# A change to a kernel

A Trainium2 kernel in Tile for eight cores. Each change is traced through the code before it is run; then its result is given, and at the end why.

## The inputs

From the reference program:

~~~python
D_MODEL = 1024
BATCH = 1
SEQ = 4096
DEPTH = 1
CHUNK = 64
Q_BLOCK = 128
FOX_HEADS = 8
FOX_HEAD_DIM = 64
FOX_WIDTH = FOX_HEADS * FOX_HEAD_DIM
RET_HEADS = 4
RET_HEAD_DIM = 128
RET_WIDTH = RET_HEADS * RET_HEAD_DIM
D_MIX = FOX_WIDTH + RET_WIDTH
SPLIT_SIZES = [FOX_WIDTH, FOX_WIDTH, FOX_WIDTH, FOX_WIDTH, FOX_HEADS, RET_WIDTH, RET_WIDTH, RET_WIDTH, RET_WIDTH]
D_IN = sum(SPLIT_SIZES)
ROPE_BASE = 10000.0
NORM_EPS = 1e-6
GN_EPS = 1e-5
kernel_name = "hybrid_fox_retention_block"
_drawn_inputs = setup_float32
def setup_float32(seed: int = 0) -> dict:
    key = jax.random.key(0)
    kx, kg1, kin, kfb, kout, kg2 = jax.random.split(key, 6)
    x = jax.random.normal(kx, (BATCH, SEQ, D_MODEL), jnp.float32)
    pre_norm_gain = 1.0 + 0.02 * jax.random.normal(kg1, (DEPTH, D_MODEL), jnp.float32)
    w_in = jax.random.normal(kin, (DEPTH, D_MODEL, D_IN), jnp.float32) * (D_MODEL ** -0.5)
    fox_forget_bias = jnp.linspace(1.0, 6.0, FOX_HEADS, dtype=jnp.float32)[None, :] + 0.01 * jax.random.normal(kfb, (DEPTH, FOX_HEADS), jnp.float32)
    w_out = jax.random.normal(kout, (DEPTH, D_MIX, D_MODEL), jnp.float32) * (D_MIX ** -0.5)
    post_norm_gain = 1.0 + 0.02 * jax.random.normal(kg2, (DEPTH, D_MODEL), jnp.float32)
    return {"x": x, "pre_norm_gain": pre_norm_gain, "w_in": w_in, "fox_forget_bias": fox_forget_bias, "w_out": w_out, "post_norm_gain": post_norm_gain}
def setup_float32(seed=0):
    import zlib
    import numpy as np
    out = dict(_drawn_inputs(seed))
    spreads = {}
    factors = {}
    for name, (base, spread) in spreads.items():
        noise = np.random.default_rng([zlib.crc32(name.encode()), seed]).standard_normal(out[name].shape)
        drawn = base * np.exp(spread * noise) if base else spread * noise
        out[name] = __import__('jax').numpy.asarray(drawn.astype(out[name].dtype))
    for name, factor in factors.items():
        out[name] = (out[name] * factor).astype(out[name].dtype)
    return out
def setup_inputs():
    return {k: jnp.asarray(v).astype(jnp.bfloat16) for k, v in setup_float32(0).items()}
~~~

## The kernel

This version passes the check below.

~~~python
import numpy as np
import ml_dtypes
import concourse.bass as bass
import concourse.tile as tile
from concourse import mybir
from concourse.libnrt import (
    PhysicalAddress,
    crosses_d2d,
    get_dma_mask_from_physical,
    logical_to_physical_core_id,
)
from concourse.kernels.custom_comms.mesh import (
    tile_mesh_allgather_device,
    tile_mesh_alltoall_device,
)
BF = mybir.dt.bfloat16
F32 = mybir.dt.float32
ACT = mybir.ActivationFunctionType
ALU = mybir.AluOpType
AX = mybir.AxisListType
GROUPS = [list(range(8))]
NP_BF = ml_dtypes.bfloat16
AXES = ("core_a", "core_b", "hbm")
VW = 68
def input_shard_spec():
    return {"x": (None, AXES, None)}
def _tables():
    lg = np.log1p(-np.exp(np.linspace(np.log(1.0 / 32), np.log(1.0 / 512), 4)))
    inv = 1.0 / (10000.0 ** (np.arange(64) / 64.0))
    ang = np.arange(4096)[:, None] * inv[None, :]
    cos, sin = np.cos(ang), np.sin(ang)
    rope = np.stack([cos, -sin, sin], 1).reshape(8, 4, 128, 3, 64).transpose(0, 2, 1, 3, 4)
    rope = np.ascontiguousarray(rope.reshape(8, 128, 768)).astype(NP_BF)
    i = np.arange(128)
    sc = 128.0 ** -0.5
    dec = np.zeros((128, 4, 4, 128))
    for h in range(4):
        for d in range(4):
            m = np.exp(lg[h] * np.abs(128 * d + i[None, :] - i[:, None]))
            if d == 0:
                m = m * ((i[:, None] // 64) <= (i[None, :] // 64))
            dec[:, h, d, :] = m * sc
    dec = dec.reshape(128, 2048).astype(NP_BF)
    loc = np.arange(512)
    qdec = np.exp(lg[:, None] * (loc[None, :] + 1.0))
    qdec = np.broadcast_to(qdec.reshape(1, 2048), (128, 2048)).astype(NP_BF)
    kdec = np.exp(lg[None, None, :] * (511.0 - (np.arange(4)[None, :, None] * 128 + i[:, None, None]))) * sc
    kdec = kdec.reshape(128, 16).astype(np.float32)
    wst = np.zeros((8, 8, 4))
    for r in range(8):
        for s in range(r):
            wst[r, s] = np.exp(lg * 512.0 * (r - 1 - s))
    wst = np.broadcast_to(wst.reshape(8, 1, 32), (8, 128, 32)).astype(np.float32)
    tri = (i[:, None] <= i[None, :]).astype(NP_BF)
    ident = np.eye(128).astype(NP_BF)
    neg = np.where(i[:, None] > i[None, :], -1e30, 0.0).astype(NP_BF)
    ones = np.ones((128, 128)).astype(NP_BF)
    blk = np.zeros((128, 2))
    blk[:64, 0] = 1
    blk[64:, 1] = 1
    cst = np.concatenate([tri, ident, neg, ones, blk.astype(NP_BF)], axis=1)
    return rope, dec, np.ascontiguousarray(qdec), kdec, np.ascontiguousarray(wst), cst
def kernel(tc, ins, outs):
    nc = tc.nc
    out = outs[0]
    rope_np, dec_np, qdec_np, kdec_np, wst_np, cst_np = _tables()
    rope_d = nc.inline_tensor(rope_np, name="ropetab")
    dec_d = nc.inline_tensor(dec_np, name="dectab")
    qdec_d = nc.inline_tensor(qdec_np, name="qdectab")
    kdec_d = nc.inline_tensor(kdec_np, name="kdectab")
    wst_d = nc.inline_tensor(wst_np, name="wsttab")
    cst_d = nc.inline_tensor(cst_np, name="csttab")
    x = ins["x"][0]
    w_in = ins["w_in"][0].rearrange("(k p) c -> p k c", p=128)
    w_out = ins["w_out"][0].rearrange("(k p) c -> p k c", p=128)
    pid = nc.sync.partition_id()
    from contextlib import ExitStack
    with ExitStack() as es:
        cp = es.enter_context(tc.sbuf_pool(name="const", bufs=1))
        wk = es.enter_context(tc.sbuf_pool(name="work", bufs=2))
        pp = es.enter_context(tc.sbuf_pool(name="pt", bufs=3))
        ps_s = es.enter_context(tc.psum_pool(name="ps_s", bufs=2))
        ps_a = es.enter_context(tc.psum_pool(name="ps_a", bufs=1))
        ps_g = es.enter_context(tc.psum_pool(name="ps_g", bufs=2))
        def T(name, shape, dt=BF, tag="", bufs=None):
            return cp.tile(shape, dt, name=name, tag=tag or name, bufs=bufs)
        xin = T("xin", [128, 4, 1024])
        cst = T("cst", [128, 514])
        g1b = T("g1b", [128, 1024])
        nc.scalar.dma_start(out=cst[:, 0:256], in_=cst_d[:, 0:256])
        for t in range(4):
            nc.sync.dma_start(out=xin[:, t, :], in_=x[t * 128:(t + 1) * 128, :])
        nc.scalar.dma_start(out=g1b[:], in_=ins["pre_norm_gain"][0:1, :].broadcast_to([128, 1024]))
        nc.scalar.dma_start(out=cst[:, 256:514], in_=cst_d[:, 256:514])
        tri, ident, neg, ones = cst[:, 0:128], cst[:, 128:256], cst[:, 256:384], cst[:, 384:512]
        def wload(name, c0, n, eng):
            t = T(name, [128, 8, n], tag="w" if n == 512 else "", bufs=4 if n == 512 else None)
            for k in ((0, 4), (4, 8)) if name == "wfv" else ((0, 8),):
                eng.dma_start(out=t[:, k[0]:k[1]], in_=w_in[:, k[0]:k[1], c0:c0 + n])
            return t
        wfv = wload("wfv", 1024, 512, nc.sync)
        wff = wload("wff", 2048, 8, nc.gpsimd)
        fbb = T("fbb", [128, 8])
        nc.gpsimd.dma_start(out=fbb[:], in_=ins["fox_forget_bias"][0:1, :].broadcast_to([128, 8]))
        wfk = wload("wfk", 512, 512, nc.sync)
        wfq = wload("wfq", 0, 512, nc.sync)
        wrk = wload("wrk", 2568, 512, nc.sync)
        rope = T("rope", [128, 4, 3, 64])
        nc.sync.dma_start(out=rope[:], in_=rope_d[bass.ds(pid, 1)].rearrange("o p (t c d) -> p (o t) c d", t=4, c=3))
        kdec = T("kdec", [128, 4, 4], F32)
        nc.sync.dma_start(out=kdec[:], in_=kdec_d[:, :].rearrange("p (t h) -> p t h", t=4))
        wst = T("wst", [128, 8, 4], F32)
        nc.sync.dma_start(out=wst[:], in_=wst_d[bass.ds(pid, 1)].rearrange("o p (r h) -> p (o r) h", r=8))
        wrv = wload("wrv", 3080, 512, nc.sync)
        wrq = wload("wrq", 2056, 512, nc.sync)
        dec = T("dec", [128, 4, 512])
        nc.sync.dma_start(out=dec[:], in_=dec_d[:, :].rearrange("p (h c) -> p h c", h=4))
        qdec = T("qdec", [128, 4, 512])
        nc.sync.dma_start(out=qdec[:], in_=qdec_d[:, :].rearrange("p (h c) -> p h c", h=4))
        wfz = wload("wfz", 1536, 512, nc.sync)
        wrz = wload("wrz", 3592, 512, nc.sync)
        wo = T("wo", [128, 8, 1024])
        nc.sync.dma_start(out=wo[:], in_=w_out)
        g2b = T("g2b", [128, 1024])
        nc.sync.dma_start(out=g2b[:], in_=ins["post_norm_gain"][0:1, :].broadcast_to([128, 1024]))
        mhalf = T("mhalf", [128, 16], F32)
        nc.vector.memset(mhalf[:], -0.5)
        def rsqrt(o, i, n):
            nc.gpsimd.tensor_tensor(out=o, in0=i, in1=mhalf[:, 0:n], op=ALU.pow)
        ENG = mybir.EngineType
        I32 = mybir.dt.int32
        LIMIT = 60.0
        from collections import deque
        from itertools import chain
        es.enter_context(tc.manual_schedule(engines={ENG.PE, ENG.Activation, ENG.DVE, ENG.Pool}))
        xT = T("xT", [128, 8, 512])
        KT = T("KT", [128, 8, 512])
        QT = T("QT", [128, 8, 512])
        nc.gpsimd.memset(QT[64:128].rearrange("p r c -> p (r c)").bitcast(F32), 0.0)
        v_send = T("v_send", [128, 8, 4, VW], tag="vsz")
        one32 = T("one32", [128, 32], F32)
        nc.vector.memset(one32[:], 1.0)
        pf = ps_a.tile([128, 4, 8], F32, name="acc0")
        warm = T("warm", [128, 1], F32)
        nc.scalar.activation(warm[:], one32[:, 0:1], ACT.Square)
        ring = {"wide": True, "n": 0}
        def gtile(shape, dt=F32):
            ring["n"] += 1
            if ring["wide"] and ring["n"] % 2:
                return ps_s.tile(shape, dt, name="st")
            return ps_g.tile(shape, dt, name="g")
        def proj_mm(p, w, t, ks=range(8)):
            for k in ks:
                nc.tensor.matmul(p[:], lhsT=xT[:, k, t * 128:(t + 1) * 128], rhs=w[:, k, :], start=(k == 0), stop=(k == 7))
        def proj_nat(w, t):
            p = gtile([128, 512], F32)
            proj_mm(p, w, t)
            return p
        def norm_stat(t):
            ssq = wk.tile([128, 1], F32, name="ssq", bufs=4)
            if t != 1:
                sq = wk.tile([128, 1024], BF, name="y")
                nc.scalar.activation(sq[:], xin[:, t, :], ACT.Square, accum_out=ssq[:])
            else:
                sqv = wk.tile([128, 1024], BF, name="y")
                nc.vector.scalar_tensor_tensor(out=sqv[:], in0=xin[:, t, :], scalar=1.0, in1=xin[:, t, :], op0=ALU.mult, op1=ALU.mult, accum_out=ssq[:])
            return ssq
        def norm_rstd(ssq):
            ms = wk.tile([128, 1], F32, name="ms", bufs=4)
            nc.vector.tensor_scalar(ms[:], ssq[:], 1.0 / 1024, 1e-6, op0=ALU.mult, op1=ALU.add)
            rstd = wk.tile([128, 1], F32, name="rstd", bufs=4)
            rsqrt(rstd[:], ms[:], 1)
            return rstd
        def norm_scale(t, rstd):
            xs = wk.tile([128, 1024], BF, name="xs")
            nc.vector.scalar_tensor_tensor(out=xs[:], in0=xin[:, t, :], scalar=rstd[:], in1=g1b[:], op0=ALU.mult, op1=ALU.mult)
            return xs
        def norm_tr(t, xs):
            pt = gtile([128, 8, 128], BF)
            for k in range(8):
                nc.tensor.transpose(pt[:, k, :], xs[:, k * 128:(k + 1) * 128], ident)
            nc.scalar.copy(out=xT[:, :, t * 128:(t + 1) * 128], in_=pt[:])
        def v_tile(t):
            for k in range(8):
                nc.tensor.matmul(pf[:, t, :], lhsT=xT[:, k, t * 128:(t + 1) * 128], rhs=wff[:, k, :], start=(k == 0), stop=(k == 7), skip_group_check=True)
            p = proj_nat(wfv, t)
            nc.vector.tensor_copy(out=v_send[:, :, t, 0:64], in_=p[:].rearrange("p (h d) -> p h d", h=8))
        sqs = [norm_stat(t) for t in (0, 1, 2, 3)]
        rstds = [norm_rstd(q) for q in sqs[:2]]
        xs0 = norm_scale(0, rstds[0])
        xs1 = norm_scale(1, rstds[1])
        rstds += [norm_rstd(q) for q in sqs[2:]]
        norm_tr(0, xs0)
        norm_tr(1, xs1)
        xs2 = norm_scale(2, rstds[2])
        v_tile(0)
        norm_tr(2, xs2)
        xs3 = norm_scale(3, rstds[3])
        norm_tr(3, xs3)
        nc.gpsimd.memset(v_send[:, :, :, 64:VW], 2.0)
        nc.gpsimd.memset(KT[64:128].rearrange("p r c -> p (r c)").bitcast(F32), 0.0)
        nc.gpsimd.memset(KT[64:66, :, :], 1.0)
        for t in range(1, 4):
            v_tile(t)
        fl = T("fl", [128, 4, 8], F32)
        nc.vector.tensor_tensor(out=fl[:], in0=pf[:], in1=fbb[:].unsqueeze(1).broadcast_to([128, 4, 8]), op=ALU.add)
        fa = T("fa", [128, 32], F32)
        flf = fl[:].rearrange("p t h -> p (t h)")
        nc.scalar.activation(fa[:], flf, ACT.Abs)
        fe = T("fe", [128, 32], F32)
        nc.scalar.activation(fe[:], fa[:], ACT.Exp, scale=-1.0)
        fln = T("fln", [128, 32], F32)
        nc.scalar.activation(fln[:], fe[:], ACT.Ln, bias=1.0)
        logf = T("logf", [128, 4, 8], F32)
        nc.vector.scalar_tensor_tensor(out=logf[:].rearrange("p t h -> p (t h)"), in0=flf, scalar=0.0, in1=fln[:], op0=ALU.min, op1=ALU.subtract)
        lf_th = logf[:].rearrange("p t h -> p h t")
        nc.vector.tensor_copy(out=v_send[:, :, :, 65], in_=lf_th)
        nc.vector.tensor_tensor(out=v_send[:, :, :, 66], in0=lf_th, in1=v_send[:, :, :, 65], op=ALU.subtract)
        Vr = T("Vr", [128, 32, VW])
        tile_mesh_alltoall_device(tc, Vr[:].rearrange("p (r t) c -> p r (t c)", r=8), v_send[:].rearrange("p r t c -> p r (t c)"), replica_groups=GROUPS)
        for which, w in ((1, wfk), (0, wfq)):
            qk_send = T(f"qk_send{which}", [64, 8, 512], tag="big", bufs=2)
            for m in range(4):
                p = gtile([128, 512], F32)
                for k in range(8):
                    nc.tensor.matmul(p[:], lhsT=w[:, k, m * 128:(m + 1) * 128], rhs=xT[:, k, :], start=(k == 0), stop=(k == 7))
                sc = 1.0 if which else 0.125
                nc.scalar.activation(qk_send[:, 2 * m, :], p[0:64, :], ACT.Copy, scale=sc)
                nc.vector.tensor_scalar(qk_send[:, 2 * m + 1, :], p[64:128, :], sc, None, op0=ALU.mult)
            tile_mesh_alltoall_device(tc, (KT if which else QT)[0:64], qk_send[:], replica_groups=GROUPS)
        qT = T("qT", [128, 4, 512])
        kT = T("kT", [128, 4, 512])
        kd = T("kd", [128, 4, 512], tag="kdz")
        rv = T("rv", [128, 4, 512])
        def rope_mul(which, t, p):
            pb = wk.tile([128, 4, 2, 64], BF, name="pb", tag="th")
            nc.scalar.copy(out=pb[:].rearrange("p h c d -> p (h c d)"), in_=p[:])
            a = wk.tile([128, 4, 2, 64], BF, name="rota")
            bb = wk.tile([128, 4, 2, 64], BF, name="rotb")
            nc.vector.tensor_tensor(out=a[:].rearrange("p h c d -> p (h c) d"), in0=pb[:].rearrange("p h c d -> p (h c) d"), in1=rope[:, t, 0:1, :].broadcast_to([128, 8, 64]), op=ALU.mult)
            for c in range(2):
                nc.vector.tensor_tensor(out=bb[:, :, c, :], in0=pb[:, :, 1 - c, :], in1=rope[:, t, 1 + c:2 + c, :].broadcast_to([128, 4, 64]), op=ALU.mult)
            rot = wk.tile([128, 512], BF, name="rot")
            nc.vector.tensor_tensor(out=rot[:], in0=a[:].rearrange("p h c d -> p (h c d)"), in1=bb[:].rearrange("p h c d -> p (h c d)"), op=ALU.add)
            if which:
                for h in range(4):
                    nc.vector.tensor_scalar(kd[:, t, h * 128:(h + 1) * 128], rot[:, h * 128:(h + 1) * 128], kdec[:, t, h:h + 1], None, op0=ALU.mult)
            return rot
        def ret_tr(which, t, rot, eng):
            pt = gtile([128, 4, 128], BF)
            for h in range(4):
                nc.tensor.transpose(pt[:, h, :], rot[:, h * 128:(h + 1) * 128], ident)
            dst = (kT if which else qT)[:, :, t * 128:(t + 1) * 128]
            if eng == "act":
                nc.scalar.copy(out=dst, in_=pt[:])
            else:
                nc.vector.tensor_copy(out=dst, in_=pt[:])
        pn = ps_a.tile([128, 3, 32], F32, name="acc0")
        hl = T("hl", [128, 2, 32])
        rows = T("rows", [64, 128])
        negc = T("negc", [128, 32], F32)
        cg = T("cg", [128, 32], F32)
        def c_mm():
            pc = gtile([128, 2, 32], F32)
            for a, m in ((0, tri), (1, ones)):
                for c in (65, 66):
                    nc.tensor.matmul(pc[:, a, :], lhsT=m, rhs=Vr[:, :, c], start=(c == 65), stop=(c == 66), skip_group_check=True)
            cc = T("cc", [128, 2, 32], F32)
            nc.vector.tensor_copy(out=cc[:], in_=pc[:])
            incl = T("incl", [128, 32], F32)
            nc.vector.tensor_tensor_scan(out=incl[:], data0=one32[:], data1=cc[:, 1, :], initial=0.0, op0=ALU.mult, op1=ALU.add)
            nc.vector.tensor_tensor(out=cg[:], in0=incl[:], in1=cc[:, 1, :], op=ALU.subtract)
            nc.vector.tensor_tensor(out=cg[:], in0=cg[:], in1=cc[:, 0, :], op=ALU.add)
            nc.vector.tensor_scalar(negc[:], cg[:], -1.0, None, op0=ALU.mult)
        def qk_prod(r):
            prod = wk.tile([64, 2, 512], BF, name="xs")
            nc.vector.tensor_tensor(out=prod[:], in0=QT[0:64, r:r + 2, :], in1=KT[0:64, r:r + 2, :], op=ALU.mult)
            return prod
        def qk_norm_mm(col, r, prod):
            for i in range(8):
                nc.tensor.matmul(pn[:, col, 4 * r + i:4 * r + i + 1], lhsT=prod[:, i // 4, (i % 4) * 128:(i % 4 + 1) * 128], rhs=ones[0:64, 0:1], start=True, stop=True, skip_group_check=True)
        def r_rows():
            rr = T("rr", [128, 32], F32)
            nc.vector.tensor_tensor(out=rr[:], in0=cg[:], in1=pn[:, 0, :], op=ALU.subtract)
            nc.vector.tensor_copy(out=hl[:, 0, :], in_=rr[:])
            nc.vector.tensor_tensor(out=hl[:, 1, :], in0=rr[:], in1=hl[:, 0, :], op=ALU.subtract)
        def r_put(dst):
            pr = gtile([64, 128], BF)
            nc.tensor.transpose(pr[:], hl[:].rearrange("p a j -> p (a j)"), ident)
            nc.vector.tensor_copy(out=rows[:], in_=pr[:])
            for a in range(2):
                nc.sync.dma_start(
                    out=dst[64 + a:65 + a].rearrange("o r (t i) -> o (r t) i", t=4),
                    in_=rows[32 * a:32 * a + 32, :])
        e_all = T("e_all", [128, 8, 512], tag="w", bufs=4)
        def sq_piece(i):
            src = (KT if i < 4 else QT)[0:64, 2 * (i % 4):2 * (i % 4) + 2, :]
            t = wk.tile([64, 2, 512], BF, name="sqp", tag="y")
            nc.scalar.activation(t[:], src, ACT.Square)
            return t
        def sq_mm(i, t):
            qk_norm_mm(2 if i < 4 else 1, 2 * (i % 4), t)
        prev = None
        sqt = {}
        for t in range(4):
            p = proj_nat(wrk, t)
            if t == 3:
                sq_mm(1, sqt.pop(1))
            rot = rope_mul(1, t, p)
            if t > 1:
                sqt[2 * t - 4] = sq_piece(2 * t - 4)
            if prev is not None:
                ret_tr(1, t - 1, prev, "dve")
            prev = rot
            p = proj_nat(wrv, t)
            if t > 1:
                sq_mm(2 * t - 4, sqt.pop(2 * t - 4))
            nc.scalar.copy(out=rv[:, t, :], in_=p[:])
            if t > 1:
                sqt[2 * t - 3] = sq_piece(2 * t - 3)
        pe = ps_a.tile([128, 4, 128], F32, name="acc1")
        def e_mm():
            for h in range(4):
                for t in range(4):
                    nc.tensor.matmul(pe[:, h, :], lhsT=kd[:, t, h * 128:(h + 1) * 128], rhs=rv[:, t, h * 128:(h + 1) * 128], start=(t == 0), stop=(t == 3), skip_group_check=True)
            e_send = T("e_send", [128, 512])
            nc.scalar.copy(out=e_send[:], in_=pe[:].rearrange("p h d -> p (h d)"))
            tile_mesh_allgather_device(tc, e_all[:], e_send[:], "R p f -> S p R f", replica_groups=GROUPS)
        p = proj_nat(wrq, 0)
        sq_mm(3, sqt.pop(3))
        ret_tr(1, 3, prev, "act")
        e_mm()
        rot = rope_mul(0, 0, p)
        sqt[4], sqt[5] = sq_piece(4), sq_piece(5)
        c_mm()
        pr0 = qk_prod(0)
        pr2 = qk_prod(2)
        p = proj_nat(wrq, 1)
        ret_tr(0, 0, rot, "act")
        sq_mm(4, sqt.pop(4))
        sq_mm(5, sqt.pop(5))
        sqt[6], sqt[7] = sq_piece(6), sq_piece(7)
        qk_norm_mm(0, 0, pr0)
        qk_norm_mm(0, 2, pr2)
        pr4 = qk_prod(4)
        pr6 = qk_prod(6)
        rot = rope_mul(0, 1, p)
        p = proj_nat(wrq, 2)
        qk_norm_mm(0, 4, pr4)
        qk_norm_mm(0, 6, pr6)
        sq_mm(6, sqt.pop(6))
        sq_mm(7, sqt.pop(7))
        r_rows()
        nm = T("nm", [128, 2])
        nc.vector.tensor_reduce(out=nm[:], in_=pn[:, 1:3, :], op=ALU.max, axis=AX.X)
        ret_tr(0, 1, rot, "act")
        rot = rope_mul(0, 2, p)
        r_put(QT)
        p = proj_nat(wrq, 3)
        pm = gtile([1, 2, 128], F32)
        for c in range(2):
            nc.tensor.matmul(pm[:, c, :], lhsT=nm[:, c:c + 1], rhs=ident, start=True, stop=True, skip_group_check=True)
        mm = T("mm", [1, 4], F32)
        nc.vector.tensor_reduce(out=mm[:, 0:2], in_=pm[:], op=ALU.max, axis=AX.X)
        nc.vector.tensor_tensor(out=mm[:, 2:3], in0=mm[:, 0:1], in1=mm[:, 1:2], op=ALU.mult)
        unsafe = T("unsafe", [1, 1], I32)
        nc.vector.tensor_scalar(unsafe[:], mm[:, 2:3], (0.5 * LIMIT) ** 2, None, op0=ALU.is_gt)
        ret_tr(0, 2, rot, "act")
        rot3 = rope_mul(0, 3, p)
        def true_max():
            nc.vector.tensor_copy(out=hl[:, 0, :], in_=negc[:])
            nc.vector.tensor_tensor(out=hl[:, 1, :], in0=negc[:], in1=hl[:, 0, :], op=ALU.subtract)
            r_put(KT)
            nc.vector.memset(QT[64:66], 1.0)
            rr = T("rrm", [128, 32], F32)
            qf, kf = QT[:].rearrange("p r c -> p (r c)"), KT[:].rearrange("p r c -> p (r c)")
            with tc.For_i(0, 8) as r:
                m4 = wk.tile([128, 4], F32, name="m4", bufs=1)
                for t in range(4):
                    n = (t + 1) * 128
                    p = gtile([128, 512], F32)
                    nc.tensor.matmul(p[:, 0:n], lhsT=qf[:, bass.ds(r * 512 + t * 128, 128)], rhs=kf[:, bass.ds(r * 512, n)], start=True, stop=False, skip_group_check=True)
                    nc.tensor.matmul(p[:, n - 128:n], lhsT=neg, rhs=ident, start=False, stop=True, skip_group_check=True)
                    nc.vector.tensor_reduce(out=m4[:, t:t + 1], in_=p[:, 0:n], op=ALU.max, axis=AX.X)
                with tc.For_i(0, r) as rk:
                    x4 = wk.tile([128, 4], F32, name="x4", bufs=1)
                    for t in range(4):
                        p = gtile([128, 512], F32)
                        nc.tensor.matmul(p[:], lhsT=qf[:, bass.ds(r * 512 + t * 128, 128)], rhs=kf[:, bass.ds(rk * 512, 512)], start=True, stop=True)
                        nc.vector.tensor_reduce(out=x4[:, t:t + 1], in_=p[:], op=ALU.max, axis=AX.X)
                    nc.vector.tensor_tensor(out=m4[:], in0=m4[:], in1=x4[:], op=ALU.max)
                nc.vector.tensor_copy(out=rr[:, bass.ds(r * 4, 4)], in_=m4[:])
            nc.vector.tensor_scalar(rr[:], rr[:], -1.0, None, op0=ALU.mult)
            nc.vector.tensor_copy(out=hl[:, 0, :], in_=rr[:])
            nc.vector.tensor_tensor(out=hl[:, 1, :], in0=rr[:], in1=hl[:, 0, :], op=ALU.subtract)
            r_put(QT)
            nc.vector.memset(KT[64:66], 1.0)
        o_recvs = [None] * 4
        def units(b):
            us, room = [], [0, 0]
            for j in range(32):
                rj, tj = divmod(j, 4)
                rm = rj if tj <= b else rj + 1
                if rm > 7:
                    continue
                if rm < 4:
                    us.append([(j, rm, 0)])
                    continue
                n = 8 - rm
                bank = next((k for k in range(2) if room[k] >= n), None)
                if bank is None:
                    us.append([])
                    room, bank = [4, 4], 0
                c0 = 4 * bank + 4 - room[bank]
                us[-1].append((j, rm, c0 - rm))
                room[bank] -= n
            return us
        def attention(b):
            acc0 = ps_a.tile([128, 4, 65], F32, name="acc0")
            acc1 = ps_a.tile([128, 4, 65], F32, name="acc1")
            accs = (acc0, acc1)
            pend = []
            def av(unit, P):
                for j, rm, sh in unit:
                    for r in range(rm, 8):
                        c0 = (r + sh) * 128
                        nc.tensor.matmul(accs[r // 4][:, r % 4, :], lhsT=P[:, c0:c0 + 128], rhs=Vr[:, j, 0:65], start=(j == 0 and r % 4 == 0), stop=(j == 4 * r + b), skip_group_check=True)
            def qk(unit):
                st = ps_s.tile([128, 1024], F32, name="st")
                P = pp.tile([128, 1024], BF, name="P")
                for j, rm, sh in unit:
                    rj, tj = divmod(j, 4)
                    lhs = KT[:, rj, tj * 128:(tj + 1) * 128]
                    for hf in range(2):
                        r0, r1 = max(rm, 4 * hf), 4 * hf + 4
                        if r0 >= r1:
                            continue
                        diag = tj == b and r0 <= rj < r1
                        nc.tensor.matmul(st[:, (r0 + sh) * 128:(r1 + sh) * 128], lhsT=lhs, rhs=QT[:, r0:r1, b * 128:(b + 1) * 128], start=True, stop=not diag, skip_group_check=True)
                        if diag:
                            nc.tensor.matmul(st[:, (rj + sh) * 128:(rj + sh + 1) * 128], lhsT=ident, rhs=neg, start=False, stop=True, skip_group_check=True)
                for j, rm, sh in unit:
                    c0, c1 = (rm + sh) * 128, (8 + sh) * 128
                    nc.scalar.activation(P[:, c0:c1], st[:, c0:c1], ACT.Exp, bias=negc[:, j:j + 1])
                return P
            for u in units(b):
                P = qk(u)
                pend.append((u, P))
                if len(pend) > 2:
                    av(*pend.pop(0))
                n = sum(8 - rm for _, rm, _ in u)
                yield n * 102, n * 107 + 60 * len(u)
            for i, a in enumerate(pend):
                yield 600, 1000
                av(*a)
            o_send = wk.tile([128, 8, 64], BF, name="o_send")
            for hf in range(2):
                rec = wk.tile([128, 4], F32, name="rec")
                nc.vector.reciprocal(rec[:], accs[hf][:, :, 64])
                nc.vector.tensor_tensor(out=o_send[:, 4 * hf:4 * hf + 4, :], in0=accs[hf][:, :, 0:64], in1=rec[:].unsqueeze(2).broadcast_to([128, 4, 64]), op=ALU.mult)
            o_recv = T(f"o_recv{b}", [128, 8, 64])
            tile_mesh_alltoall_device(tc, o_recv[:], o_send[:], replica_groups=GROUPS)
            o_recvs[b] = o_recv
        szr = T("szr", [128, 4, 512], tag="kdz")
        szf = T("szf", [128, 4, 512], tag="vsz")
        mixT = T("mixT", [128, 8, 512], tag="w", bufs=4)
        scd = T("scd", [128, 4, 1280], tag="p12")
        soff = (0, 512, 896, 1152)
        qg = T("qg", [128, 4, 512])
        ew = e_all
        def gate(w, g, t):
            p = gtile([128, 512], F32)
            for k in (0, 2, 4):
                proj_mm(p, w, t, range(k, k + 2))
                yield ("mid", 525)
            proj_mm(p, w, t, range(6, 8))
            th = wk.tile([128, 512], BF, name="th", tag="th")
            nc.scalar.activation(th[:], p[:], ACT.Tanh, scale=0.5)
            nc.vector.scalar_tensor_tensor(out=g[:, t, :], in0=th[:], scalar=1.0, in1=p[:], op0=ALU.add, op1=ALU.mult)
            yield 525
        def to_mixT(src, e0, t):
            pt = gtile([128, 4, 128], BF)
            for h in range(4):
                nc.tensor.transpose(pt[:, h, :], src[:, h * 128:(h + 1) * 128], ident)
            nc.vector.tensor_copy(out=mixT[:, e0:e0 + 4, t * 128:(t + 1) * 128], in_=pt[:])
        def ret_out(t, res):
            p = gtile([128, 4, 128], F32)
            for h in range(4):
                for a in range(t + 1):
                    nc.tensor.matmul(p[:, h, :], lhsT=scd[:, h, soff[a] + (t - a) * 128:soff[a] + (t - a + 1) * 128], rhs=rv[:, a, h * 128:(h + 1) * 128], start=(a == 0), stop=False, skip_group_check=True)
                nc.tensor.matmul(p[:, h, :], lhsT=qg[:, h, t * 128:(t + 1) * 128], rhs=ew[:, 0, h * 128:(h + 1) * 128], start=False, stop=True, skip_group_check=True)
                if h < 3:
                    yield ("mid", (t + 2) * 66)
            oret = wk.tile([128, 4, 128], F32, name="oret")
            nc.vector.tensor_copy(out=oret[:], in_=p[:])
            yield (t + 2) * 66
            st6 = wk.tile([128, 4, 6], F32, name="st6")
            mv = wk.tile([128, 4, 2], F32, name="mv")
            for h in range(4):
                nc.vector.bn_stats(st6[:, h, :], oret[:, h, :])
            for h in range(4):
                nc.vector.bn_aggr(mv[:, h, :], st6[:, h, :])
            ve = wk.tile([128, 4], F32, name="ve")
            nc.vector.tensor_scalar(ve[:], mv[:, :, 1], 4.0, 4e-5, op0=ALU.mult, op1=ALU.add)
            rs = wk.tile([128, 4], F32, name="rs")
            rsqrt(rs[:], ve[:], 4)
            yield ("lag", 2500)
            on = wk.tile([128, 512], BF, name="on")
            for h in range(4):
                nc.vector.tensor_scalar(on[:, h * 128:(h + 1) * 128], oret[:, h, :], mv[:, h, 0:1], rs[:, h:h + 1], op0=ALU.subtract, op1=ALU.mult)
            mr = wk.tile([128, 512], BF, name="mr")
            nc.vector.tensor_tensor(out=mr[:], in0=on[:], in1=szr[:, t, :], op=ALU.mult)
            res.append(mr)
            yield 0
        ov = out[0].rearrange("(r t p) d -> t p r d", r=8, t=4)
        def gather_y(t, y, s):
            w = s.stop - s.start
            y_all = T("y_all", [128, 7, w], tag="big", bufs=2)
            with tc.collective(replica_groups=GROUPS, shared_outs=[y_all[:]], sems=2, alternate_barrier_sems=True) as cc:
                for arm in tc.SwitchCoreId([ENG.Pool, ENG.SP], n=128):
                    rank = arm.logical % 8
                    base = arm.logical - rank
                    phys = [logical_to_physical_core_id(base + r, arm.node_id_4) for r in range(8)]
                    adr = [PhysicalAddress.from_phys(p, node_id=arm.node_id_4) for p in phys]
                    mask = [get_dma_mask_from_physical(p, phys[0]) for p in phys]
                    far = [int(crosses_d2d(a.pnc, adr[0].pnc)) for a in adr]
                    if rank == 0:
                        nc.sync.dma_start(out=ov[t][:, 0, s], in_=y[:, s])
                        cc.wait_entry_barrier(synchronizes=[y_all[:]])
                        for grp in range(2):
                            cores = [r for r in range(1, 8) if far[r] == grp]
                            if not cores:
                                continue
                            runs = []
                            for r in cores:
                                if runs and runs[-1][1] == r:
                                    runs[-1][1] = r + 1
                                else:
                                    runs.append([r, r + 1])
                            cc.wait_inc(cc.sems[grp], sum(bin(mask[r]).count("1") for r in cores), acquire=[y_all[:, a - 1:e - 1] for a, e in runs])
                            for a, e in runs:
                                nc.sync.dma_start(out=ov[t][:, a:e, s], in_=y_all[:, a - 1:e - 1])
                    else:
                        cc.remote_dma(y_all[:, rank - 1, :], y[:, s], remote_sem=cc.sems[far[rank]], pid=adr[0].pnc, routing_id=adr[0].rid, dma_engine_mask=mask[rank])
        def out_tile(t):
            last = t == 3
            mf = wk.tile([128, 512], BF, name="mf", bufs=1)
            p0 = [gtile([128, 512], F32) for _ in range(2)] if last else None
            def half(p, n, es):
                for e in es:
                    nc.tensor.matmul(p[:], lhsT=mixT[:, e, t * 128:(t + 1) * 128], rhs=wo[:, e, n * 512:(n + 1) * 512], start=(e == 4), stop=(e == 3))
            if last:
                for n in range(2):
                    half(p0[n], n, (4, 5, 6, 7))
            nc.vector.tensor_tensor(out=mf[:], in0=o_recvs[t][:].rearrange("p h d -> p (h d)"), in1=szf[:, t, :], op=ALU.mult)
            if not last:
                yield ("lag", 2000)
            to_mixT(mf, 0, t)
            yield ("lag", 260 if last else 1500)
            ph = []
            ss2 = wk.tile([128, 2], F32, name="ss2")
            y = wk.tile([128, 1024], BF, name="y")
            for n in range(2):
                if last:
                    p = p0[n]
                else:
                    p = gtile([128, 512], F32)
                    for es in ((4, 5), (6, 7), (0, 1)):
                        half(p, n, es)
                        yield ("mid", 525)
                half(p, n, (0, 1, 2, 3) if last else (2, 3))
                s = slice(n * 512, (n + 1) * 512)
                nc.scalar.activation(y[:, s], p[:], ACT.Square, accum_out=ss2[:, n:n + 1])
                yt = wk.tile([128, 512], F32, name="yt")
                nc.vector.tensor_tensor(out=yt[:], in0=p[:], in1=g2b[:, s], op=ALU.mult)
                ph.append(yt)
                yield 525
            ms = wk.tile([128, 1], F32, name="ms", bufs=4)
            nc.vector.tensor_tensor(out=ms[:], in0=ss2[:, 0:1], in1=ss2[:, 1:2], op=ALU.add)
            nc.vector.tensor_scalar(ms[:], ms[:], 1.0 / 1024, 1e-6, op0=ALU.mult, op1=ALU.add)
            rstd = wk.tile([128, 1], F32, name="rstd", bufs=4)
            rsqrt(rstd[:], ms[:], 1)
            if not last:
                yield ("lag", 2500)
            for n in range(2):
                s = slice(n * 512, (n + 1) * 512)
                nc.vector.scalar_tensor_tensor(out=y[:, s], in0=ph[n][:], scalar=rstd[:], in1=xin[:, t, s], op0=ALU.mult, op1=ALU.add)
                if last:
                    gather_y(t, y, s)
            if not last:
                gather_y(t, y, slice(0, 1024))
        def scores():
            for h in range(4):
                nc.vector.tensor_tensor(out=qg[:, h], in0=qT[:, h], in1=qdec[:, h], op=ALU.mult)
                for a in range(4):
                    n = (4 - a) * 128
                    p = gtile([128, 512], F32)
                    nc.tensor.matmul(p[:, 0:n], lhsT=kT[:, h, a * 128:(a + 1) * 128], rhs=qT[:, h, a * 128:512], start=True, stop=True)
                    nc.vector.tensor_tensor(out=scd[:, h, soff[a]:soff[a] + n], in0=p[:, 0:n], in1=dec[:, h, 0:n], op=ALU.mult)
                    yield n / 1.95
        def state_in():
            for c in range(4):
                r2 = slice(2 * c, 2 * c + 2)
                nc.gpsimd.tensor_tensor(out=ew[:, r2].rearrange("p r (h d) -> p (r h) d", h=4), in0=e_all[:, r2].rearrange("p r (h d) -> p (r h) d", h=4), in1=wst[:, r2].rearrange("p r h -> p (r h)").unsqueeze(2).broadcast_to([128, 8, 128]), op=ALU.mult)
            for n in (4, 2, 1):
                nc.gpsimd.tensor_tensor(out=ew[:, 0:n, :], in0=ew[:, 0:n, :], in1=ew[:, n:2 * n, :], op=ALU.add)
        def weave(main, side):
            for d in main:
                yield d if isinstance(d, tuple) else ("mid", d)
                e = next(side, None)
                if e is not None:
                    yield ("mid", e)
            yield from side
        sched = {"now": 0.0, "budget": 0.0, "mid": None, "mixed": set()}
        main, ready = deque(), []
        def ret_task(t):
            mr = []
            yield from ret_out(t, mr)
            yield ("lag", 3500)
            to_mixT(mr[0], 4, t)
            sched["mixed"].add(t)
            yield 260
        def first_tr():
            ret_tr(0, 3, rot3, "dve")
            yield 260
        main.extend([
            gate(wrz, szr, 0),
            gate(wfz, szf, 0),
            first_tr(),
            weave(chain(gate(wrz, szr, 1), gate(wfz, szf, 1), gate(wrz, szr, 2)), scores()),
            ret_task(0),
            gate(wfz, szf, 2),
            ret_task(1),
            gate(wrz, szr, 3),
            ret_task(2),
            gate(wfz, szf, 3),
            ret_task(3),
        ])
        def pick():
            if sched["mid"]:
                return sched["mid"]
            for i, (at, task) in enumerate(ready):
                if at <= sched["now"]:
                    return ready.pop(i)[1]
            return main.popleft() if main else None
        def pump(drain=False):
            while sched["budget"] > 0 or drain:
                task = pick()
                if task is None:
                    if drain and ready:
                        sched["now"] = min(at for at, _ in ready)
                        continue
                    return
                d = next(task, None)
                sched["mid"] = None
                if d is None:
                    continue
                kind, ns = d if isinstance(d, tuple) else ("go", d)
                if kind == "lag":
                    ready.append((sched["now"] + ns, task))
                    continue
                sched["budget"] -= ns
                sched["now"] += ns
                if kind == "mid":
                    sched["mid"] = task
                else:
                    main.appendleft(task)
        RATIO = 0.55
        state_in()
        sched["budget"] = 4400.0
        pump()
        with tc.If(nc.values_load(unsafe[0:1, 0:1], min_val=0, max_val=1) > 0):
            true_max()
        ring["wide"] = False
        sent = {}
        for b in range(4):
            for pe_ns, act_ns in attention(b):
                fill = max(RATIO * pe_ns, act_ns - pe_ns)
                for t in [t for t, at in sent.items() if sched["now"] - at > 17000 and t in sched["mixed"]]:
                    del sent[t]
                    ready.insert(0, (0.0, out_tile(t)))
                sched["budget"] += fill
                sched["now"] += pe_ns
                pump()
            if b < 3:
                sent[b] = sched["now"]
        ring["wide"] = True
        for t in list(sent):
            ready.append((0.0, out_tile(t)))
        pump(drain=True)
        for _ in out_tile(3):
            pass
~~~

## The check

Each version is built for the chip and then run in the instruction-level simulator with its race detector on. The run must end, and the outputs must be finite and agree with the reference within bounds. A version can fail by a data race, a semaphore race, a deadlock, NaN or inf, wrong values, a read of memory that it has not written, or a refusal by the build. The simulator fills memory that was never written with NaN and refuses most reads of bytes that still belong to an earlier tile. Tile gives a tile its slot at its first write; tiles of one tag take their slots in the order in which the code first writes them, while other ready work may be reordered; a deadlock over slots is found when the kernel is built. The race detector takes semaphore waits and drains, with what follows from them, as order. Queue order serves between TensorE's matmuls and transposes, except in the row-tile case below; on another engine it does not order a compute instruction's write after an earlier compute instruction's read, whatever the distance. It also counts as data races, when nothing orders them, two engines on one PSUM bank and 32-partition quadrant, reads included; two matmuls from different row tiles of one tiling mode into one bank and quadrant; and two Pool instructions in which different Q7 cores both read or both write the same 16 partitions, the cores being counted from each operand's start partition. A wait on an engine's compute instruction covers its earlier compute instructions. Most reads of SBUF or PSUM bytes last written under another tensor's name are refused, padding included.

## Change 1, to the kernel above

~~~diff
--- before.py
+++ after.py
@@ -232,9 +232,11 @@
         kT = T("kT", [128, 4, 512])
         kd = T("kd", [128, 4, 512], tag="kdz")
         rv = T("rv", [128, 4, 512])
-        def rope_mul(which, t, p):
-            pb = wk.tile([128, 4, 2, 64], BF, name="pb", tag="th")
+        def rope_in(p):
+            pb = wk.tile([128, 4, 2, 64], BF, name="pb", tag="on")
             nc.scalar.copy(out=pb[:].rearrange("p h c d -> p (h c d)"), in_=p[:])
+            return pb
+        def rope_mul(which, t, pb):
             a = wk.tile([128, 4, 2, 64], BF, name="rota")
             bb = wk.tile([128, 4, 2, 64], BF, name="rotb")
             nc.vector.tensor_tensor(out=a[:].rearrange("p h c d -> p (h c) d"), in0=pb[:].rearrange("p h c d -> p (h c) d"), in1=rope[:, t, 0:1, :].broadcast_to([128, 8, 64]), op=ALU.mult)
@@ -306,7 +308,7 @@
             p = proj_nat(wrk, t)
             if t == 3:
                 sq_mm(1, sqt.pop(1))
-            rot = rope_mul(1, t, p)
+            rot = rope_mul(1, t, rope_in(p))
             if t > 1:
                 sqt[2 * t - 4] = sq_piece(2 * t - 4)
             if prev is not None:
@@ -330,7 +332,7 @@
         sq_mm(3, sqt.pop(3))
         ret_tr(1, 3, prev, "act")
         e_mm()
-        rot = rope_mul(0, 0, p)
+        rot = rope_mul(0, 0, rope_in(p))
         sqt[4], sqt[5] = sq_piece(4), sq_piece(5)
         c_mm()
         pr0 = qk_prod(0)
@@ -344,7 +346,7 @@
         qk_norm_mm(0, 2, pr2)
         pr4 = qk_prod(4)
         pr6 = qk_prod(6)
-        rot = rope_mul(0, 1, p)
+        rot = rope_mul(0, 1, rope_in(p))
         p = proj_nat(wrq, 2)
         qk_norm_mm(0, 4, pr4)
         qk_norm_mm(0, 6, pr6)
@@ -354,9 +356,9 @@
         nm = T("nm", [128, 2])
         nc.vector.tensor_reduce(out=nm[:], in_=pn[:, 1:3, :], op=ALU.max, axis=AX.X)
         ret_tr(0, 1, rot, "act")
-        rot = rope_mul(0, 2, p)
+        pb2 = rope_in(p)
+        p = proj_nat(wrq, 3)
         r_put(QT)
-        p = proj_nat(wrq, 3)
         pm = gtile([1, 2, 128], F32)
         for c in range(2):
             nc.tensor.matmul(pm[:, c, :], lhsT=nm[:, c:c + 1], rhs=ident, start=True, stop=True, skip_group_check=True)
@@ -365,8 +367,7 @@
         nc.vector.tensor_tensor(out=mm[:, 2:3], in0=mm[:, 0:1], in1=mm[:, 1:2], op=ALU.mult)
         unsafe = T("unsafe", [1, 1], I32)
         nc.vector.tensor_scalar(unsafe[:], mm[:, 2:3], (0.5 * LIMIT) ** 2, None, op0=ALU.is_gt)
-        ret_tr(0, 2, rot, "act")
-        rot3 = rope_mul(0, 3, p)
+        pb3 = rope_in(p)
         def true_max():
             nc.vector.tensor_copy(out=hl[:, 0, :], in_=negc[:])
             nc.vector.tensor_tensor(out=hl[:, 1, :], in0=negc[:], in1=hl[:, 0, :], op=ALU.subtract)
@@ -620,13 +621,15 @@
             to_mixT(mr[0], 4, t)
             sched["mixed"].add(t)
             yield 260
-        def first_tr():
-            ret_tr(0, 3, rot3, "dve")
+        def late_tr(t, pb):
+            rot = rope_mul(0, t, pb)
+            yield ("lag", 2500)
+            ret_tr(0, t, rot, "dve")
             yield 260
         main.extend([
-            gate(wrz, szr, 0),
+            late_tr(2, pb2),
+            late_tr(3, pb3),
             gate(wfz, szf, 0),
-            first_tr(),
             weave(chain(gate(wrz, szr, 1), gate(wfz, szf, 1), gate(wrz, szr, 2)), scores()),
             ret_task(0),
             gate(wfz, szf, 2),
@@ -667,8 +670,8 @@
                     main.appendleft(task)
         RATIO = 0.55
         state_in()
-        sched["budget"] = 4400.0
-        pump()
+        for _ in gate(wrz, szr, 0):
+            pass
         with tc.If(nc.values_load(unsafe[0:1, 0:1], min_val=0, max_val=1) > 0):
             true_max()
         ring["wide"] = False
~~~

### Trace

1. Hunks, in order.
 - `rope_mul` is split. `rope_in(p)` does the ACT copy from PSUM into `pb`, whose tag moves from "th" to "on" in `wk` (2 buffers). `rope_mul` takes `pb`.
 - Three calls become `rope_mul(.., rope_in(p))`: the k loop, q0 and q1; the last two take the split form.
 - For q2, `pb2 = rope_in(p)` comes first, then `proj_nat(wrq, 3)`, then `r_put(QT)`.
 - `ret_tr(0, 2, ..)` and `rope_mul(0, 3, p)` leave the straight code; `pb3 = rope_in(p)` takes their place.
 - `first_tr` becomes `late_tr(t, pb)`: rope, lag 2500, `ret_tr` by DVE. It heads `main` for t = 2 and 3.
 - `gate(wrz, szr, 0)` leaves `main`, and the 4400 ns pump before the `If` becomes a loop that runs that gate.

2. Are the two slots of "on" enough? The writers in code order are k0, k1, k2, k3, q0, q1, pb2, pb3, then `on` in `ret_out`. pb2 needs q0's slot, whose last readers are the DVE multiplies of `rope_mul(0, 0, ..)`, emitted earlier. pb3 needs q1's slot, and `rope_mul(0, 1, ..)` is emitted before `pb2`. The next user of the tag is `ret_task(0)`, which must come after both `late_tr` ropes. In `main` both stand ahead of it, and the rope part runs in each task's first `next`, before the lag. The slots are therefore free by then. Sizes agree: 4·2·64 bf16 = 512 bf16 = 1024 bytes. No growth under the shared tag.

3. Slots of "rot". q0's and q1's readers are `ret_tr(0, 0, ..)` and `ret_tr(0, 1, ..)`, both emitted before the pump. `late_tr(2)` and `late_tr(3)` hold the two slots during their lags, and no later code writes "rot". The ring closes there.

4. PSUM in the straight code. The order becomes p(q2), pt of `ret_tr(0,1)`, p(q3), `pr`, `pm`, gate p. With `wide` on they alternate between "st" and "g", two slots each. `pm` reuses the place of p(q2), released by `rope_in`; the gate tile reuses pt's, released by the ACT copy. Every reader is emitted before the writer that wants its slot, so the chain cannot close into a cycle. `rope_in` is ACT reading PSUM and writing SBUF, as it was. `r_put` now follows the projection, but `hl` is written in `r_rows` before it.

5. The serious question: does `scores()` read `qT` before `late_tr` fills columns 256:512? `scores` begins with `in0=qT[:, h]` (all 512 columns), and the dependency follows emission order, so an early emission would read unwritten bytes. The pump is worked by hand, with now = 0 and budget = 0.
 - Unit j=0, n=8: pe 816, fill 448.8; now 816. `pick` takes late_tr(2): rope, lag to 3316. Budget is unchanged, so late_tr(3): rope, lag to 3316. Then gate(wfz,0): 525; budget -76.2, now 1341, held as mid.
 - j=1, n=7: pe 714, fill 392.7: budget 316.5, now 2055; gate piece: -208.5, now 2580.
 - j=2: budget 184.2, now 3294; gate piece: -340.8, now 3819.
 - j=3: budget 51.9, now 4533; last gate piece "go": -473.1, now 5058.
 - j=4: budget -80.4, now 5772; nothing runs.
 - j=5, n=6: fill 336.6: budget 256.2, now 6384. `ready` is searched before `main`; 3316 <= 6384, so `ret_tr(0, 2, ..)`; -3.8.
 - j=6: budget 332.8; `ret_tr(0, 3, ..)`; 72.8 left. The finished tasks are popped, and only now does `weave` start.
 Both transposes precede the first `scores` step. These numbers are Python constants, so the order does not vary from run to run.

6. Narrow ring. After the `If` and up to the drain, `gtile` uses only "g", two slots. `ret_tr` in `late_tr` takes one tile, with its DVE reader emitted at once; it cannot land inside a gate because `pick` returns the mid task first. In `weave` a gate's tile is held while one score tile at a time is used. In the old version the 4400 was spent by two gates (4200) and `first_tr` (260), so `weave` already ran wholly under the narrow ring; its pattern of holds is unaltered.

7. Does deferring more work let an `out_tile` precede its `ret_task`? The loop tests `t in sched["mixed"]`, but the final `for t in list(sent)` does not. Work in `main`: 520 + 7·2100 + 2626 + 4736 = about 22580 ns. Fill: n sums 120, 128, 136, 144, at 56.1 each plus two 400s per block: about 7530, 7980, 8430, 8880, total about 32800. `ret_task(0)` ends near 12300 to 14500, late in b=1; then `out_tile(0)` takes 4200. `out_tile(1)` can enter only once tile 1 is mixed, late in b=2 or early in b=3. Even with both counted, `main` ends by about 31000 < 32800. Inside the blocks, `out_tile(2)` can run ahead of what remains only after tile 2 is mixed. `ret_task(2)` starts at 17600 of main work, at worst near 26000 with both out tiles, about a quarter into b=3; some 19000 ns of `now` remain there against about 7000 of lags and work. Tile 2 is mixed in time. `ret_task(3)`, if unfinished, is ended by `pump(drain=True)` before `out_tile(3)`.

8. Slots of `oret`, `mr`, `yt` under the moved schedule. A gate of 2100 fill advances `now` by well over 5000, more than either lag, so at most two `ret_task`s hold `oret` or `mr` together. `out_tile` starts are more than 17000 apart, so `yt` pairs do not overlap. The drain holds at most tile 2, and tile 3 follows it.

9. The earlier gate. `szr` shares "kdz" with `kd`, whose last readers are in `e_mm`, emitted before. `szf` takes the "vsz" slot after the alltoall of `v_send`, now later than before. `wrz` is loaded. `mixT` takes a "w" slot only in `ret_task(0)`, after the last `wrq` projection.

10. Across the `If`: `pb2` and `pb3` are written by ACT before it and read by DVE after it, and `true_max` writes neither "on" nor "rot". Its `gtile` parity flips (one earlier tile instead of four), yet each loop body takes four tiles, two per tag, each read at once. DVE's `qT` writes and the PE reads are ordinary tile dependencies.

11. Weighing. No read before write, slot cycle or illegal operand appears. The riskiest access is `scores` reading `qT[:, h]`; it is closed by `pick` searching `ready` before `main`, with both lags expired at now = 6384. The residual risk is the schedule arithmetic in steps 7 and 8, which has margin. The forecast is a pass.

Verdict before the run: it passes the check (chance of passing: 87 in 100).

### Result

The version deadlocked.

~~~text
concourse.bass_interp.DeadlockException: Deadlock detected!
Tile yt_2260 (needed by I-2261, InstTensorTensor from kernel.py::576) is waiting for a slot of tag 'yt' (without tag= or offset=, a tile's tag is its name) of pool 'work' (bufs=2); all of that tag's slots are held by yt_2000, yt_2088.
If the tiles on a line above must be live at the same time, raise bufs= for their tag or give some of them another tag.
Core 0, ins I-2274, InstTensorScalarPtr from kernel.py::588 deadlocked waiting for instruction I-2261, InstTensorTensor from kernel.py::576 to start in instruction I-2274
Core 0, ins I-2275, InstTensorScalarPtr from kernel.py::588 deadlocked waiting for instruction I-2274, InstTensorScalarPtr from kernel.py::588 to start in instruction I-2275
Core 0, ins I-2281, BassTileSwitchBlock from kernel.py::521 deadlocked waiting for instruction I-2274, InstTensorScalarPtr from kernel.py::588 to complete in instruction I-2281
Core 0, ins I-2281, BassTileSwitchBlock from kernel.py::521 deadlocked waiting for instruction I-2275, InstTensorScalarPtr from kernel.py::588 to complete in instruction I-2281
Core 0, ins I-2555, InstTensorTensor from kernel.py::576 deadlocked waiting for instruction I-2261, InstTensorTensor from kernel.py::576 to start in instruction I-2555
Core 0, ins I-2555, InstTensorTensor from kernel.py::576 deadlocked waiting for instruction I-2275, InstTensorScalarPtr from kernel.py::588 to start in instruction I-2555
Core 0, ins I-2569, InstTensorTensor from kernel.py::556 deadlocked waiting for instruction I-2555, InstTensorTensor from kernel.py::576 to start in instruction I-2569
Core 0, ins I-2571, InstTensorTensor from kernel.py::580 deadlocked waiting for instruction I-2569, InstTensorTensor from kernel.py::556 to start in instruction I-2571
Core 0, ins I-2572, InstTensorScalarPtr from kernel.py::581 deadlocked waiting for instruction I-2571, InstTensorTensor from kernel.py::580 to complete in instruction I-2572
[cut]
~~~

## Trying a fix

The message leaves `yt_2260` waiting while `yt_2000` and `yt_2088` hold both slots. Line 576 writes `yt`; line 588 reads it. I-2274 and I-2275, which read the held pair, were emitted after I-2261, so DVE reaches I-2261 first and stops. One `out_tile` had written both halves and yielded `("lag", 2500)`; another then ran its first half, 2100 ns kept as `mid`. I-2569, an `mf` write between I-2555 and I-2571, shows a second overlap. Moving the gate and ropes delays `ret_task(0)`; `mixed` then holds `out_tile(0)` back beyond its 17000 ns, while later tiles keep their own times, so step 8's spacing fails. A repair can admit one non-last `out_tile` at a time, in both launches. More `yt` buffers cost 2 KiB each, near the SBUF limit, and leave single-buffered `mf` exposed. The drain's launch also skips `mixed`. The message is cut after I-2572.

~~~diff
--- before.py
+++ after.py
@@ -613,5 +613,5 @@
                     yield ("mid", e)
             yield from side
-        sched = {"now": 0.0, "budget": 0.0, "mid": None, "mixed": set()}
+        sched = {"now": 0.0, "budget": 0.0, "mid": None, "mixed": set(), "out": False}
         main, ready = deque(), []
         def ret_task(t):
@@ -627,4 +627,10 @@
             ret_tr(0, t, rot, "dve")
             yield 260
+        def out_task(t):
+            while sched["out"] or t not in sched["mixed"]:
+                yield ("lag", 500)
+            sched["out"] = True
+            yield from out_tile(t)
+            sched["out"] = False
         main.extend([
             late_tr(2, pb2),
@@ -682,5 +688,5 @@
                 for t in [t for t, at in sent.items() if sched["now"] - at > 17000 and t in sched["mixed"]]:
                     del sent[t]
-                    ready.insert(0, (0.0, out_tile(t)))
+                    ready.insert(0, (0.0, out_task(t)))
                 sched["budget"] += fill
                 sched["now"] += pe_ns
@@ -690,5 +696,5 @@
         ring["wide"] = True
         for t in list(sent):
-            ready.append((0.0, out_tile(t)))
+            ready.append((0.0, out_task(t)))
         pump(drain=True)
         for _ in out_tile(3):
~~~

`out` stays set across every lag of a tile, so both line 588 reads are emitted before the next tile's first `yt`; the same holds for `mf` and `y`. Waiting tasks hold no tile, and the drain moves `now` to the earliest lag, so polling ends. Tile 3 runs after the drain. No buffer is added. The remaining risk is a hidden slot cycle among `oret`, `on` and `mr` under the moved schedule, which a hand estimate of the task order does not show. Chance of passing: 84 in 100.

The patched version passed the check.

The run confirms that one non-last `out_tile` at a time removes the slot deadlock and that no `oret`, `on` or `mr` cycle lay behind it; the patched version was not run on a chip. The patch cures the fault for the check. It gives up filling one output tile's lags with another's work. The `t not in sched["mixed"]` test also guards the drain's launch, but no run tested it alone.

## Why change 1 failed

The deciding rule is that `tc.manual_schedule` with DVE listed makes DVE issue in code order: I-2261, which needs one of the tag's two slots, stands ahead of the reads I-2274 and I-2275 that would free them. The admission line never tests that the earlier output tile is finished. Before the change only timing protected it: `main` held 24422 - 4460 = 19962 ns of work after the first pump, against 22582 now, so tile 0 was admitted earlier, further from tile 1.

On a chip. The build stops while the instructions are being ordered, so no program exists and nothing reaches a chip.

The trace in hindsight. Step 8 went wrong: "`out_tile` starts are more than 17000 apart, so `yt` pairs do not overlap." The distance itself is false: the 17000 counts from `sent[t]`, the end of that block's attention, not from the previous tile's start. Stepping the printed `pump`, tile 0 waits for `mixed` and is admitted at `now` about 48200, and tile 1 at about 61400, some 13000 later.

The step also assumed, uncounted, that a tile ends before the next one starts. One `out_tile` has eight pieces of 525, or 4200 ns of budget. Block 1 grants about 8020 of fill over about 22270 of `now` (its unit of n=4 with four entries gives 260, not 224.4), so 4200 alone takes about 11700. With lags of 2000, 1500 and 2500 that is about 17700, over 17000, once the fill granted during the lags goes to a gate or `ret_task` that `pick` runs in between.

Step 7 put the end of `ret_task(0)` late in b=1. With its lags of 2500 and 3500 and the work that runs in between, it ends in b=2. The step set about 31000 against 32800 with two output tiles; a third makes about 35200, so tile 2 cannot finish inside the blocks if `main` is drained too. Step 11's "has margin" rested on both. Steps 5 and 6 hold.

To carry over. When work is moved in a schedule that interleaves generators, count how long each generator holds its slots from first write to last read, lags and competing work included, and compare that with the admission interval. A gap between starts rules out overlap only where every hold is shorter than the gap; otherwise the code can test that the earlier holder is done, or give the tag buffers for both.
